# A change to a kernel

A Trainium2 kernel in Tile. Each change is traced through the code before it is run; then its result is given, and at the end why.

## The inputs

From the reference program:

~~~python
D_MODEL = 1024
BATCH = 1
SEQ = 2048
DEPTH = 1
HEAD_DIM = 64
N_HEADS = D_MODEL // HEAD_DIM
N_SB_HEADS = N_HEADS // 2
N_CA_HEADS = N_HEADS - N_SB_HEADS
D_SB = N_SB_HEADS * HEAD_DIM
D_CA = N_CA_HEADS * HEAD_DIM
D_IN = 3 * D_SB + 3 * D_CA
D_FF = 4 * D_MODEL
CHUNK = 64
LEFT_CHUNKS = 8
BAND = (LEFT_CHUNKS + 1) * CHUNK
REL_CLIP = 128
N_REL = 2 * REL_CLIP + 1
Q_BLOCK = 128
EPS = 1e-6
NEG_INF = -1e30
kernel_name = "hybrid_stickbreak_chunkrel_adaln_encoder"
_drawn_inputs = setup_inputs
def setup_inputs(seed: int = 0) -> dict:
    key = jax.random.key(seed)
    ks = jax.random.split(key, 16)
    f32 = jnp.float32
    x = jax.random.normal(ks[0], (BATCH, SEQ, D_MODEL), f32)
    c = jax.random.normal(ks[1], (BATCH, D_MODEL), f32)
    g_norm1 = 1.0 + 0.01 * jax.random.normal(ks[2], (DEPTH, D_MODEL), f32)
    w_in = jax.random.normal(ks[3], (DEPTH, D_MODEL, D_IN), f32) * D_MODEL ** -0.5
    g_q = 1.0 + 0.01 * jax.random.normal(ks[4], (DEPTH, HEAD_DIM), f32)
    g_k = 1.0 + 0.01 * jax.random.normal(ks[5], (DEPTH, HEAD_DIM), f32)
    rel_bias = 0.1 * jax.random.normal(ks[6], (DEPTH, N_CA_HEADS, N_REL), f32)
    w_o = jax.random.normal(ks[7], (DEPTH, D_MODEL, D_MODEL), f32) * D_MODEL ** -0.5
    g_norm2 = 1.0 + 0.01 * jax.random.normal(ks[8], (DEPTH, D_MODEL), f32)
    w1 = jax.random.normal(ks[9], (DEPTH, D_MODEL, D_FF), f32) * D_MODEL ** -0.5
    w2 = jax.random.normal(ks[10], (DEPTH, D_FF, D_MODEL), f32) * D_FF ** -0.5
    w_ada = jax.random.normal(ks[11], (DEPTH, D_MODEL, 6 * D_MODEL), f32) * (0.5 * D_MODEL ** -0.5)
    b_ada = 0.01 * jax.random.normal(ks[12], (DEPTH, 6 * D_MODEL), f32)
    return {"x": x, "c": c, "g_norm1": g_norm1, "w_in": w_in, "g_q": g_q, "g_k": g_k,
            "rel_bias": rel_bias, "w_o": w_o, "g_norm2": g_norm2, "w1": w1, "w2": w2,
            "w_ada": w_ada, "b_ada": b_ada}
def setup_inputs(seed=0):
    import zlib
    import numpy as np
    out = dict(_drawn_inputs(seed))
    spreads = {}
    factors = {'g_norm1': 8.0, 'g_q': 8.0, 'g_k': 8.0, 'rel_bias': 8.0, 'g_norm2': 8.0, 'b_ada': 3.443}
    for name, (base, spread) in spreads.items():
        noise = np.random.default_rng([zlib.crc32(name.encode()), seed]).standard_normal(out[name].shape)
        drawn = base * np.exp(spread * noise) if base else spread * noise
        out[name] = __import__('jax').numpy.asarray(drawn.astype(out[name].dtype))
    for name, factor in factors.items():
        out[name] = (out[name] * factor).astype(out[name].dtype)
    return out
~~~

## The kernel

This version passes the check below. Parts that the changes do not touch are left out, as marked.

~~~python
from contextlib import ExitStack
from itertools import product
import concourse.bass as bass
import concourse.tile as tile
from concourse import mybir
from concourse.masks import make_identity
from concourse._compat import with_exitstack
F32 = mybir.dt.float32
F32R = mybir.dt.float32r
BF16 = mybir.dt.bfloat16
AF = mybir.ActivationFunctionType
ALU = mybir.AluOpType
AX = mybir.AxisListType
PSUM = bass.MemoryType.PSUM
DRAM = bass.MemoryType.DRAM
P = 128
S = 2048
D = 1024
HD = 64
NH = 8
DFF = 4096
KT = D // P
TB = 512
NTB = S // TB
CW = 256
NEG = -1e30
EPS = 1e-6
class Ordered:
    def __init__(self, tc, eng):
        self.tc, self.eng = tc, eng
    def __getattr__(self, name):
        f = getattr(self.eng, name)
        return lambda *x, **y: self.tc.keep_in_program_order(f(*x, **y))
class Banks:
    def __init__(self, *homes):
        self.homes = list(homes)
    def tile(self, shape, dtype, tag, name):
        pl, tag, bufs = self.homes.pop(0)
        self.homes.append((pl, tag, bufs))
        return pl.tile(shape, dtype, tag=tag, name=name, bufs=bufs)
class Later:
    def __init__(self):
        self.jobs = []
    def add(self, ticks, job):
        self.jobs.append([ticks, job])
    def tick(self):
        for j in self.jobs:
            j[0] -= 1
        now = [j for j in self.jobs if j[0] <= 0]
        self.jobs = [j for j in self.jobs if j[0] > 0]
        for j in now:
            j[1]()
    def flush(self):
        while self.jobs:
            self.jobs.pop(0)[1]()
@with_exitstack
def encoder_kernel(ctx, tc, xT, c, g1, g2, w_in, w_rest, gqk, bias, w_o, w1, w2, w_ada, b_ada, out):
    nc = tc.nc
    act, dve, pool, sp = nc.scalar, nc.vector, nc.gpsimd, nc.sync
    pe = Ordered(tc, nc.tensor)
    osp = Ordered(tc, nc.sync)
    WIN = 640
    cpool = ctx.enter_context(tc.tile_pool(name="cpool", bufs=1))
    dram = ctx.enter_context(tc.tile_pool(name="dram", bufs=1, space=DRAM))
    rp = ctx.enter_context(tc.tile_pool(name="rp", bufs=2))
    rows = {}
    ring = ctx.enter_context(tc.tile_pool(name="ring", bufs=3))
    padr = ctx.enter_context(tc.tile_pool(name="padr", bufs=1, side="right"))
    padr.tile([P, 56], F32, tag="pad", name="padr")
    pz = ctx.enter_context(tc.tile_pool(name="pz", bufs=4, space=PSUM))
    zb, db = (pz, "z", 4), (pz, "ps", 2)
    dense = Banks(db)
    hx = ctx.enter_context(ExitStack())
    hxp = hx.enter_context(tc.tile_pool(name="hxp", bufs=KT))
    def scratch(name, shape, *counts):
        return {i: dram.tile(shape, F32, name=name + "_".join(map(str, i))) for i in product(*map(range, counts))}
    scr_q = scratch("scr_q", [P, 2, TB], 2, NTB, NH // 2)
    scr_k = scratch("scr_k", [2, P, TB], 2, NTB, NH // 2)
    scr_v = scratch("scr_v", [NH // 2, P, TB // P, 2 * HD], 2, NTB, 2)
    scr_m = scratch("scr_m", [P, 2, TB], NTB, KT)
    scr_x = scratch("scr_x", [P, TB], NTB, KT)
    scr_w = scratch("scr_w", [P, KT, 2, CW], 4)
    scr_wv = scratch("scr_wv", [P, KT, 2, TB], 2)
    scr_wo = scratch("scr_wo", [P, 2, KT, P], KT)
    scr_b = scratch("scr_b", [P, WIN], NH)
    scr_h = dram.tile([P, KT, 2, TB], F32, name="scr_h")
    ident = cpool.tile([P, P], F32, name="ident")
    make_identity(nc, ident)
    identb = cpool.tile([P, P], BF16, name="identb")
    dve.tensor_copy(identb, ident)
    maskb = cpool.tile([P, P], BF16, name="maskb")
    pool.memset(maskb, 0.0)
    pool.affine_select(
        out=maskb, in_=maskb, pattern=[[1, P]], base=0, channel_multiplier=-1,
        compare_op=ALU.is_gt, fill=NEG,
    )
    ones = cpool.tile([P, P], F32, name="ones")
    pool.memset(ones, 1.0)
    zero = cpool.tile([P, 1], F32, name="zero")
    pool.memset(zero, 0.0)
    mhalf = cpool.tile([P, 2 * NH], F32, name="mhalf")
    pool.memset(mhalf, -0.5)
    gcol = cpool.tile([P, 2, KT], F32, name="gcol")
    gqk_sb = cpool.tile([P, 2], F32, name="gqk_sb")
    gqk_s = cpool.tile([P, 2], F32, name="gqk_s")
    bcol = cpool.tile([P, 6 * KT], F32, name="bcol")
    mod = cpool.tile([P, 6 * KT], F32, name="mod")
    aff = cpool.tile([P, 2, KT], F32, name="aff")
    cols = cpool.tile([P, 184], F32, name="cols")
    pool.memset(cols, 0.0)
    small = {t: [cols[:, 8 * (4 * i + j) : 8 * (4 * i + j) + 1] for j in range(4)] for i, t in enumerate(("m0", "m1", "l", "r"))}
    def column(tag):
        small[tag].append(small[tag].pop(0))
        return small[tag][-1]
    later = Later()
    def split(hi, lo, src, lo_eng=None):
        act.copy(hi, src)
        (lo_eng or dve).tensor_tensor(lo, src, hi.bitcast(F32), op=ALU.subtract)
    def rsqrt(y, v, t):
        n = v.shape[-1]
        pool.tensor_tensor(y, v, mhalf[:, :n], op=ALU.pow)
        pool.tensor_tensor(t, y, y, op=ALU.mult)
        pool.tensor_tensor(t, t, v, op=ALU.mult)
        pool.tensor_scalar(t, t, -0.5, 1.5, op0=ALU.mult, op1=ALU.add)
        pool.tensor_tensor(y, y, t, op=ALU.mult)
    def norm_sums(pl, src, tg, eng=None):
        acc = pl.tile([P, TB], F32, tag="nsa", name=f"nsa{tg}")
        for k in range(KT):
            x = src(k)
            if k == 0:
                act.activation(acc, x, AF.Square)
                continue
            sq = pl.tile([P, TB], F32, tag="nsq", name=f"nsq{tg}_{k}")
            act.activation(sq, x, AF.Square)
            (eng or dve).tensor_tensor(acc, acc, sq, op=ALU.add)
        return acc
    def norm_columns(pp, acc, tg):
        pv = pp.tile([P, TB], F32, tag="ps", name=f"pv{tg}")
        for i in range(4):
            pe.matmul(pv[:, i : i + 1], acc[:, i * P : (i + 1) * P], ones[:, 0:1], start=True, stop=True)
        return pv
    def norm_powers(pl, pv, tg):
        v = pl.tile([P, 4], F32, tag="nv", name=f"nv{tg}")
        dve.tensor_scalar(v, pv[:, 0:4], 1.0 / D, EPS, op0=ALU.mult, op1=ALU.add)
        y = pl.tile([P, 4], F32, tag="ny", name=f"ny{tg}")
        t = pl.tile([P, 4], F32, tag="nt", name=f"nt{tg}")
        rsqrt(y, v, t)
        return y
    def norm_diagonal(pl, y, tg):
        dg = pl.tile([P, 4, P], F32, tag="ndg", name=f"ndg{tg}", bufs=1)
        dve.tensor_tensor(
            dg, ident.unsqueeze(1).to_broadcast([P, 4, P]), y.unsqueeze(2).to_broadcast([P, 4, P]), op=ALU.mult
        )
        return dg
    def norm_rstd(pl, pp, acc, tg, meanwhile=None):
        y = norm_powers(pl, norm_columns(pp, acc, tg), tg)
        if meanwhile:
            meanwhile()
        return norm_diagonal(pl, y, tg)
    def norm_spread(pp, dg, tg):
        pr = pp.tile([P, TB], F32, tag="ps", name=f"pr{tg}")
        for i in range(4):
            pe.matmul(pr[:, i * P : (i + 1) * P], ones, dg[:, i, :], start=True, stop=True)
        return pr
    def norm_apply(which, x, k, dst, pl, tg):
        j = 3 * which * KT + k
        a, b = aff[:, which, k : k + 1], mod[:, j : j + 1]
        hi, lo = dst[k][:, 0, :], dst[k][:, 1, :]
        act.activation(x, x, AF.Identity, scale=a, bias=b)
        split(hi, lo, x)
    def mm3(ps, st_hi, st_lo, mv_hi, mv_lo, first, last, more=False):
        pe.matmul(ps, st_hi, mv_hi, start=first, stop=False, skip_group_check=more)
        pe.matmul(ps, st_hi, mv_lo, start=False, stop=False, skip_group_check=more)
        pe.matmul(ps, st_lo, mv_hi, start=False, stop=last, skip_group_check=more)
    def store_qk(kind, ca, ps, st, pair, tb, g=None):
        if g is None:
            split(st[:, 0, :], st[:, 1, :], ps)
        else:
            act.activation(st[:, 0, :], ps, AF.Copy, scale=g)
            dve.scalar_tensor_tensor(st[:, 1, :], ps, g, st[:, 0, :].bitcast(F32), op0=ALU.mult, op1=ALU.subtract)
        at = (ca, tb, pair)
        sp.dma_start(scr_k[at].rearrange("l d t -> d l t") if kind else scr_q[at], st.bitcast(F32))
    stores, drain = [], []
    def residual(g, n, ps, xr):
        dve.scalar_tensor_tensor(xr, ps, mod[:, 2 * KT + n : 2 * KT + n + 1], xr, op0=ALU.mult, op1=ALU.add)
        stores.append(lambda: sp.dma_start(scr_x[g, n], xr))
# ... lines 187 to 192 left out
    pa, er = ctx.enter_context(ExitStack()), ctx.enter_context(ExitStack())
    if True:
        xp = er.enter_context(tc.tile_pool(name="xp", bufs=KT + 2, side="right"))
        adaw = er.enter_context(tc.tile_pool(name="adaw", bufs=4, side="right"))
        hp = er.enter_context(tc.tile_pool(name="hp", bufs=1, side="right"))
        np_ = pa.enter_context(tc.tile_pool(name="np_", bufs=2))
        padn = pa.enter_context(tc.tile_pool(name="padn", bufs=1))
        padn.tile([P, 32], F32, tag="pad", name="padn")
        stp = pa.enter_context(tc.tile_pool(name="stp", bufs=6))
        wp = pa.enter_context(tc.tile_pool(name="wp", bufs=WT))
        ppc = er.enter_context(tc.tile_pool(name="ppC", bufs=1, space=PSUM))
# ... lines 204 to 234 left out
        def weight_parts(key, m):
            f, p = key
            w = w_tile(f"{f}_{p}_{m}")
            wts.setdefault(key, []).append(w)
# ... lines 239 to 265 left out
        def project(key, tb, ht, last):
# ... lines 267 to 287 left out
            for tt in range(4):
                ps = pp.tile([P, TB], F32, tag="ps", name=f"pt{nm}_{tt}")
# ... lines 290 to 298 left out
                if kind == 2:
                    if tt % 2 == 0:
                        svs = [
                            stp.tile([P, NH // 2, 2, 2, HD], F32R, tag="st", name=f"sv{nm}_{tt}_{hf}") for hf in range(2)
                        ]
                    for hf, sv in enumerate(svs):
                        half = ps[:, hf * CW : (hf + 1) * CW].rearrange("p (h d) -> p h d", d=HD)
# ... lines 306 to 316 left out
                dve.tensor_reduce(v, sq.rearrange("p (h d) -> p h d", d=HD), axis=AX.X, op=ALU.add)
                dve.tensor_scalar(v, v, 1.0 / HD, EPS, op0=ALU.mult, op1=ALU.add)
# ... lines 319 to 321 left out
                def scale(tt=tt, ps=ps, y=y):
                    q = stp.tile([P, TB], F32, tag="qh", name=f"qh{nm}_{tt}", bufs=6)
                    qh.append(q)
                    dve.tensor_tensor(
                        q.rearrange("p (h d) -> p h d", d=HD), ps.rearrange("p (h d) -> p h d", d=HD),
                        y.unsqueeze(2).to_broadcast([P, NH, HD]), op=ALU.mult,
                    )
                scales.append([0, scale])
                if tt == 3:
                    def turn(n):
                        pt = pq.tile([P, TB], F32, tag="ps", name=f"px{nm}_{n}")
                        for i in range(4):
                            pe.transpose(pt[:, i * P : (i + 1) * P], qh[i][:, n * P : (n + 1) * P], ident)
                        store_qk(kind, 1, pt, stage(f"{nm}_{n}"), n, tb, gqk_s[:, kind : kind + 1])
# ... lines 336 to 347 left out
        def prepare_bias(h):
            b = stp.tile([P, WIN], F32, tag="bg", name=f"b{h}", bufs=2)
            sp.dma_start(b, bias[h])
            def rest():
                pool.memset(b[0:HD, WIN - HD :], NEG)
                pool.memset(b[HD:P, 0:HD], NEG)
# ... lines 354 to 365 left out
        def load_x(tb, q=None):
            xts[tb] = []
            for k in range(KT):
                xt = xp.tile([P, TB], F32, tag="xt", name=f"xt{tb}_{k}")
                (q or sp).dma_start(xt, xT[k * P : (k + 1) * P, tb * TB : (tb + 1) * TB])
                xts[tb].append(xt)
        def start_norm(tb, wait, more):
            tg = f"a{tb}"
            acc = norm_sums(np_, lambda k: xts[tb][k], tg)
            def second():
                dg = norm_rstd(np_, pq, acc, tg)
# ... lines 377 to 397 left out
        act.activation(cg[:, 0:1], zero, AF.Sigmoid)
# ... lines 399 to 404 left out
        def load_first(k):
            if k % 2 == 0:
                wraw.append(ring.tile([P, 2, 3, CW], F32, tag="r8", name=f"wf{k}"))
# ... lines 408 to 416 left out
        acc = norm_sums(np_, lambda k: xts[3][k], "a3")
# ... lines 418 to 420 left out
        dg = norm_rstd(np_, pq, acc, "a3", lambda: ada_column(KT, adas[KT]))
# ... lines 422 to 497 left out
                start_norm(1, 5, 3)
            if (job, n) == ((0, 10, 2), 0):
                norms.flush()
                end_norm(1, h_tile(1))
                load_x(0)
                behind.add(2, lambda: start_norm(0, 3, 2))
            if (job, n) == ((1, 6, 1), 2):
                norms.flush()
                end_norm(0, h_tile(0))
            if (job, n) == ((1, 6, 0), 1):
                sp.dma_start(scr_h, whole[0].bitcast(F32))
        def run_job(n):
            nonlocal credit
            key, t = jobs[n][:2], jobs[n][2]
            last = n + 1 == len(jobs) or jobs[n + 1][:2] != key
            load_raws()
            if last and key != keys[-1]:
                after = keys[keys.index(key) + 1]
                coming.extend((after, m) for m in range(len(wts.get(after, ())), count[after]))
            bank = project(key, t, hts[t], last)
            for b in range(2 if key[1] < 4 else 4):
                hook(jobs[n], b)
                next(bank)
                behind.tick()
                norms.tick()
                later.tick()
                credit += (2.4 if key[0] else 1.65) if key[1] > 3 else 1.0 * key[0]
                while todo and credit > 0:
                    cost, job = todo.pop(0)
                    job()
                    credit -= cost
            for _ in bank:
                pass
            assert not coming
        for n in range(len(jobs) - 1):
            run_job(n)
        for _, job in todo:
            job()
        todo.clear()
        behind.flush()
        affine(1)
    er.close()
    ph = ctx.enter_context(ExitStack())
    if True:
        kp0 = ph.enter_context(tc.tile_pool(name="kp0", bufs=3, side="right"))
        zp = ph.enter_context(tc.tile_pool(name="zp", bufs=6, side="right"))
        zw = ph.enter_context(tc.tile_pool(name="zw", bufs=12, side="right"))
        ppo = ctx.enter_context(tc.tile_pool(name="ppo", bufs=2, space=PSUM))
        ab = (ppo, "acc", 2)
        ldq = osp
        sp = nc.sync
        def load_q(ca, h, g):
            q = kp0.tile([P, 2, TB], F32R, tag="q", name=f"q{ca}_{h}_{g}")
            r = (h % 2) * HD
            for dup in range(2):
                ldq.dma_start(q[dup * HD : (dup + 1) * HD, :, :].bitcast(F32), scr_q[ca, g, h // 2][r : r + HD])
            return q
        def load_k(ca, h, tb, n, nm):
            k = (kp1 if ca else kp0).tile([P, n * TB], F32R, tag=f"k{ca}", name=f"k{ca}_{h}_{nm}")
            r = (h % 2) * HD
            for i in range(n):
                for l in range(2):
                    ldq.dma_start(
                        k[l * HD : (l + 1) * HD, i * TB : (i + 1) * TB].bitcast(F32),
                        scr_k[ca, tb + i, h // 2][l, r : r + HD],
                    )
            return k
        def load_v(ca, h, tb, n, nm):
            v = (kp1 if ca else kp0).tile([P, n * TB // P, 2 * HD], F32R, tag=f"v{ca}", name=f"v{ca}_{h}_{nm}", bufs=3 if ca == 0 else 2)
            for i in range(n):
                ldq.dma_start(
                    v[:, i * 4 : i * 4 + 4].bitcast(F32),
                    scr_v[ca, tb + i, h // 4][h % 4],
                )
            return v
        def finish(u):
            r = (u.h % 2) * HD
            q = HD - r
            if u.h % 2 == 0:
                pend["o"] = op.tile([P, TB], F32, tag="o", name=f"o{u.nm}")
            o = pend["o"]
            tmp = op.tile([P, TB], F32, tag="otmp", name=f"otmp{u.nm}")
            act.copy(tmp[r : r + HD, :], u.acc[q : q + HD, :])
            dve.tensor_tensor(o[r : r + HD, :], u.acc[r : r + HD, :], tmp[r : r + HD, :], op=ALU.add)
            if u.h % 2:
                soon.append(lambda: keep(u, o))
        def keep(u, o):
            os = op.tile([P, 2, TB], F32R, tag="os", name=f"os{u.nm}", bufs=1)
            split(os[:, 0, :], os[:, 1, :], o, pool)
            q = act if u is units[-1] else sp
            q.dma_start(scr_m[u.g, u.ca * 4 + u.h // 2], os.bitcast(F32))
            if u.ca and u.h == NH - 1 and u.g > 0:
                filler.append(Filler(outproj, u.g))
        pend = {}
        class Unit:
            def __init__(self, h, g, first, last):
                self.h, self.g, self.first, self.last = h, g, first, last
                self.nm = f"{self.ca}_{h}_{g}"
                self.ws = []
                self.wt = {}
            def transposes(self, j):
                kb, q0, q1 = self.blocks[j]
                nm = f"{self.nm}_{kb}"
                wt = pz.tile([P, TB], F32, tag="z", name=f"wt{nm}")
                for qi in range(q0, q1):
                    pe.transpose(wt[:, qi * P : (qi + 1) * P], self.weights(qi, kb), ident)
                self.wt[j] = wt
            def parts(self, j):
                kb, q0, q1 = self.blocks[j]
                nm = f"{self.nm}_{kb}"
                wt = self.wt[j]
                wh = wtp.tile([P, TB], F32R, tag="wth", name=f"wth{nm}")
                wl = wtp.tile([P, TB], F32R, tag="wtl", name=f"wtl{nm}")
                cols = slice(q0 * P, q1 * P)
                split(wh[:, cols], wl[:, cols], wt[:, cols])
                self.wt[j] = (wh, wl, cols, kb)
            def values(self, j):
                if j == 0 and self.first:
                    pend["acc"] = ppo.tile([P, TB], F32, tag="acc", name=f"acc{self.nm}")
                self.acc = pend["acc"]
                wh, wl, cols, kb = self.wt.pop(j)
                end = self.last and j == len(self.blocks) - 1
                pe.matmul(self.acc[:, cols], self.v[:, kb, :], wh[:, cols], start=self.first and j == 0, stop=False)
                pe.matmul(self.acc[:, cols], self.v[:, kb, :], wl[:, cols], start=False, stop=end)
                if end:
                    soon.append(lambda: finish(self))
        class SB(Unit):
            ca = 0
            def __init__(self, h, g, c):
                self.c = c
                super().__init__(h, g, c == g, c == NTB - 1)
                self.nm += f"_{c}"
                self.diag = c == g
                self.weight = 0.7 if self.diag else 1.0
                self.blocks = [(kb, 0, kb + 1 if self.diag else 4) for kb in (3, 2, 1, 0)]
            def load(self):
                if self.first:
                    pend["q"] = load_q(0, self.h, self.g)
                    pend["last"] = [None] * 4
                self.q = pend["q"]
                self.carry = pend["last"]
                self.k = load_k(0, self.h, self.c, 1, f"{self.g}_{self.c}")
            def load_values(self):
                self.v = load_v(0, self.h, self.c, 1, f"{self.g}_{self.c}")
            def scores(self, qi):
                nm = f"{self.nm}_{qi}"
                c0 = qi * P if self.diag else 0
                n = TB - c0
# ... lines 646 to 652 stand in the diff
                nm = f"{self.nm}_{qi}"
                c0 = qi * P if self.diag else 0
                n = TB - c0
                z = self.z
                b = zw.tile([P, TB], F32, tag="w", name=f"b{nm}")
                pt = zp.tile([P, TB + 1], F32, tag="p", name=f"p{nm}")
                act.activation(b[:, :n], z[:, :n], AF.Sigmoid, scale=0.125)
                act.activation(z[:, :n], z[:, :n], AF.Sigmoid, scale=-0.125)
                before = ones[:, 0:1] if self.diag else self.carry[qi]
                pool.tensor_copy(pt[:, 0:1], before)
                dve.tensor_tensor_scan(
                    pt[:, 1 : n + 1], z[:, :n], zero.to_broadcast([P, n]), 1.0 if self.diag else before,
                    op0=ALU.mult, op1=ALU.add,
                )
                pool.tensor_tensor(b[:, :n], b[:, :n], pt[:, :n], op=ALU.mult)
                self.carry[qi] = pt[:, n : n + 1]
                self.ws.append((b, c0))
            def soft2(self, qi):
                pass
            def weights(self, qi, kb):
                w, c0 = self.ws[qi]
                return w[:, kb * P - c0 : (kb + 1) * P - c0]
        class CA(Unit):
            ca = 1
            def __init__(self, h, g):
                super().__init__(h, g, True, True)
                self.weight = 0.9 * (1 if g < NTB - 1 else 0.75)
                self.nk = min(2 * TB, S - g * TB)
                order = [3] + [kb for kb in (4, 2, 1, 0, 5, 6, 7) if kb < self.nk // P]
                self.blocks = [(kb, max(0, kb - 4), min(4, kb + 1)) for kb in order]
            def load(self):
                h, g, nk = self.h, self.g, self.nk
                self.q = load_q(1, h, g)
                self.k = load_k(1, h, g, nk // TB, f"{g}")
                self.bt = op.tile([P, WIN], F32, tag="bias", name=f"bias{h}_{g}", bufs=2)
                n = min(WIN, nk)
                sp.dma_start(self.bt[:, :n], scr_b[h,][:, :n])
            def load_values(self):
                self.v = load_v(1, self.h, self.g, self.nk // TB, f"{self.g}")
            def size(self, qi):
                n = min(WIN, self.nk - qi * P)
                return n, min(n, TB)
            def scores(self, qi):
                nm = f"{self.nm}_{qi}"
                n, hn = self.size(qi)
                if qi == 0 and n > hn:
                    self.tails = pz.tile([P, TB], F32, tag="z", name=f"ct{nm}")
                    for i in range(STEPS):
                        t = self.tails[:, i * P : (i + 1) * P]
                        ks = slice(i * P + TB, i * P + WIN)
                        for l in range(2):
                            pe.matmul(t, self.q[:, l, i * P : (i + 1) * P], self.k[:, ks], start=l == 0, stop=l == 1)
                self.z = z = pz.tile([P, TB], F32, tag="z", name=f"cz{nm}")
                ks = slice(qi * P, qi * P + hn)
                for l in range(2):
                    pe.matmul(z[:, :hn], self.q[:, l, qi * P : (qi + 1) * P], self.k[:, ks], start=l == 0, stop=l == 1)
            def tail(self, qi):
                nm = f"{self.nm}_{qi}"
                n, hn = self.size(qi)
                s = zp.tile([P, WIN], F32, tag="p", name=f"s{nm}")
                m = 3e38
                if n > hn:
                    m = column("m0")
                    t = self.tails[:, qi * P : (qi + 1) * P]
                    dve.tensor_tensor_reduce(s[:, hn:n], t, self.bt[:, hn:n], -1.0, 3e38, ALU.add, ALU.min, m)
                self.sm[qi] = (s, m)
            def soft1(self, qi):
                nm = f"{self.nm}_{qi}"
                n, hn = self.size(qi)
                if qi == 0:
                    self.sm = {}
                    self.tail(0)
                self.s, m = self.sm.pop(qi)
                self.m = column("m1")
                dve.tensor_tensor_reduce(
                    self.s[:, :hn], self.z[:, :hn], self.bt[:, :hn], -1.0, m, ALU.add, ALU.min, self.m
                )
                if qi < STEPS - 1:
                    self.tail(qi + 1)
            def soft2(self, qi):
                nm = f"{self.nm}_{qi}"
                n = min(WIN, self.nk - qi * P)
                e = zw.tile([P, WIN], F32, tag="w", name=f"e{nm}")
                l = column("l")
                r = column("r")
                act.activation(e[:, :n], self.s[:, :n], AF.Exp, bias=self.m, scale=-1.0, accum_out=l)
                self.ws.append(e)
                def scale():
                    dve.reciprocal(r, l)
                    pool.tensor_tensor(e[:, :n], e[:, :n], r.to_broadcast([P, n]), op=ALU.mult)
                first.append(scale)
            def weights(self, qi, kb):
                return self.ws[qi][:, (kb - qi) * P : (kb - qi + 1) * P]
        RESTS = {"wait": 4, "start": 3}
        resident = {}
        svs = []
        turn = [0]
        class Filler:
# ... lines 751 to 754 left out
            def fetch(self, n):
                while len(self.tiles) < n:
                    pl = (hx2, hxp, hxp)[turn[0] % 3]
                    turn[0] += 1
                    for k in range(len(self.tiles), len(self.tiles) + KT // 2):
                        t = pl.tile([P, 2, TB], F32R, tag="hx", name=f"fx{turn[0]}_{k}")
                        sp.dma_start(t.bitcast(F32), self.src(k))
                        self.tiles.append(t)
# ... lines 763 to 766 left out
            def load(self):
                if self.loaders:
                    self.ws.append(self.loaders.pop(0)())
# ... lines 770 to 777 left out
        def fill_qkv(self, tb, ht, pieces):
# ... lines 779 to 808 left out
            for n, piece in enumerate(pieces):
# ... lines 810 to 814 left out
                for j in range(banks):
# ... lines 816 to 818 left out
                    for k in range(KT):
                        if j == banks - 1:
                            while coming and coming[0][0] <= k:
                                nxt.append(coming.pop(0)[1]())
# ... lines 823 to 831 left out
                    def keep():
                        if piece not in wide:
                            st = fp.tile([P, 2, TB], F32R, tag="st", name=f"st{nm}")
                            store_qk(piece // 2, 0, ps, st, piece % 2 * 2 + j, tb)
                        else:
                            if j % 2 == 0:
                                svs[:] = [
                                    fp.tile([P, NH // 2, 2, 2, HD], F32R, tag="st", name=f"sv{nm}_{hf}") for hf in range(2)
                                ]
                            for hf, sv in enumerate(svs):
                                half = ps[:, hf * CW : (hf + 1) * CW].rearrange("p (h d) -> p h d", d=HD)
                                split(sv[:, :, j % 2, 0, :], sv[:, :, j % 2, 1, :], half)
                                if j % 2:
                                    sp.dma_start(
                                        scr_v[piece // 6, tb, hf][:, :, j - 1 : j + 1, :].rearrange("h p t e -> p h (t e)"),
                                        sv.rearrange("p h t l d -> p h (t l d)").bitcast(F32),
                                    )
                        if j == banks - 1:
                            have.add((piece, tb))
                    yield keep
        def outproj(self, g):
# ... lines 853 to 862 left out
            for n in range(KT):
# ... lines 864 to 866 left out
                if n + 2 < KT:
                    ws.append(load(n + 2))
# ... lines 869 to 881 left out
        def finish_row(g, n, ps, xr):
# ... lines 883 to 888 left out
            def square():
                sq = rows[g] if n == 0 else op.tile([P, TB], F32, tag="otmp", name=f"sq{g}_{n}")
                act.activation(sq, xr, AF.Square)
                if n:
                    soon.append(lambda: add(sq))
            def add(sq):
                pool.tensor_tensor(rows[g], rows[g], sq, op=ALU.add)
                if n == KT - 1:
                    later.add(3, second)
            def second():
                pv = norm_columns(dense, rows[g], f"m{g}")
                def powers():
                    y = norm_powers(op, pv, f"m{g}")
                    later.add(2, lambda: spread(y))
                later.add(1, powers)
            def spread(y):
                dg = norm_diagonal(op, y, f"m{g}")
                later.add(2, lambda: third(dg))
            def third(dg):
                pr = dense.tile([P, TB], F32, tag="ps", name=f"prm{g}")
                for i in range(4):
                    pe.matmul(pr[:, i * P : (i + 1) * P], ones, dg[:, i, :], start=True, stop=True)
                later.add(1, lambda: dve.tensor_copy(rows[g], pr))
            if n == 0:
                rows[g] = rp.tile([P, TB], F32, tag="r", name=f"r{g}")
            soon.append(square)
        LAG = 8
        STEPS = 4
        AVLAG = 3
        CAP = 5
        units = []
        for g in range(NTB - 1, -1, -1):
            units += [SB(h, g, c) for h in range(NH) for c in range(g, NTB)]
            units += [CA(h, g) for h in range(NH)]
        have = set()
        filler = [Filler(fill_qkv, 1, hts[1], (2, 3, 10, 0, 1)), Filler(fill_qkv, 0, None, (2, 3, 4, 10, 0, 1))]
        work = 14 * 48.0 + 5 * KT * KT * 3 / 2
        weight = STEPS * sum(u.weight for u in units) + LAG * 0.6
        credit = 0.0
        rest = 0
        late, soon, first = [], [], []
        def fill(part, more=0):
            nonlocal credit, rest, work, weight
            credit = min(credit, CAP) + part * (work - credit) / (weight * 0.95) + more
            weight -= part
            rest = max(0, rest - 1)
            while credit >= 1 and filler and not rest:
                got = next(filler[0].gen, None)
                if got is None:
                    filler.pop(0)
                elif got == "ahead":
                    for f in filler[1:2]:
                        f.ahead()
                elif callable(got):
                    soon.append(got)
                    rest = 1
                elif got in RESTS:
                    rest = RESTS[got]
                else:
                    credit -= got
                    work -= got
        def force(f):
            got = next(f.gen, None)
            if callable(got):
                got()
            return None if got is None else callable(got)
        def load(u):
            need = (10,) if u.ca else (2, 3, 0, 1) + ((4,) if u.g == 0 else ())
            if u.g < 2:
                while not all((p, u.g) in have for p in need):
                    for job in soon:
                        job()
                    soon.clear()
                    force(filler[0])
            u.load()
        def value(u, j):
            u.values(j)
        VST = 2
        AHEAD = 2
        for u in units[:AHEAD]:
            load(u)
        run_job(len(jobs) - 1)
        units[0].scores(0)
        later.flush()
        pa.close()
        hx2 = hx.enter_context(tc.tile_pool(name="hx2", bufs=KT // 2))
        xrp = hx.enter_context(tc.tile_pool(name="xrp", bufs=3))
        kp1 = ph.enter_context(tc.tile_pool(name="kp1", bufs=3, side="right"))
        op = ph.enter_context(tc.tile_pool(name="op", bufs=2))
        pado = ph.enter_context(tc.tile_pool(name="pado", bufs=1))
        pado.tile([P, 80], F32, tag="pad", name="pado")
        fp = ph.enter_context(tc.tile_pool(name="fp", bufs=3))
        wtp = ph.enter_context(tc.tile_pool(name="wtp", bufs=4))
        ldq = sp
        steps = [(u, st) for u in units for st in range(STEPS)]
        turns = {STEPS * n: 4 if u.ca else 8 for n, u in enumerate(units) if n and u.ca != units[n - 1].ca}
        for i in range(len(steps) + LAG):
            if i % STEPS == 0:
                if i // STEPS + AHEAD < len(units):
                    load(units[i // STEPS + AHEAD])
            vi = i - VST
            if vi >= 0 and vi % STEPS == 0 and vi // STEPS < len(units):
                units[vi // STEPS].load_values()
            front, fs = steps[i] if i < len(steps) else (None, 0)
            back, bs = steps[i - LAG] if i >= LAG else (None, 0)
            done = list(soon)
            soon.clear()
            js = []
            if back is not None:
                nb = len(back.blocks)
                js = range(nb * bs // STEPS, nb * (bs + 1) // STEPS)
            for j in js:
                back.transposes(j)
            if front is not None:
                front.soft1(fs)
            while first:
                first.pop(0)()
            for j in js:
                back.parts(j)
                late.append((back, j))
            if front is not None:
                front.soft2(fs)
            for job in done:
                job()
            while len(late) > AVLAG:
                value(*late.pop(0))
            if i + 1 < len(steps):
                u, st = steps[i + 1]
                u.scores(st)
            fill(front.weight if front else 0.6, turns.get(i, 0))
            later.tick()
        for u, j in late:
            value(u, j)
        while soon:
            soon.pop(0)()
        later.flush()
    sp = osp
    drain.append(True)
    ph.close()
    NP = DFF // P // 2
    HK = KT // 2
    PRODUCTS = (1, 6, 5, 7, 2, 3, 4)
    scr_hid = scratch("scr_hid", [P, 2, TB], 2, 8, NP // 2)
    scr_s = scratch("scr_s", [P, 2, TB], 7, NP // 2)
    pm = ctx.enter_context(ExitStack())
    if True:
        opp = pm.enter_context(tc.tile_pool(name="opp", bufs=8, side="right"))
        tp = pm.enter_context(tc.tile_pool(name="tp", bufs=7, side="right"))
        spare = pm.enter_context(tc.tile_pool(name="spare", bufs=1, side="right"))
        accp = pm.enter_context(tc.tile_pool(name="accp", bufs=12, side="right"))
        hop = {k: pm.enter_context(tc.tile_pool(name=f"hop{k}", bufs=1, side="right")) for k in range(2)}
        np2 = pm.enter_context(tc.tile_pool(name="np2", bufs=2, side="right"))
        pp = Banks(zb, zb, ab, db, zb, zb, ab, db)
        def operand(src, nm, eng=None, dst=None):
            o = opp.tile([P, 2, TB], F32R, tag="op", name=f"op{nm}") if dst is None else dst
            split(o[:, 0, :], o[:, 1, :], src, eng)
            return o
        homes = [ring, ring, spare, ring]
        def raw_pair(shape, dtype, name):
            homes.append(homes.pop(0))
            return homes[-1].tile(shape, dtype, tag="r8", name=name)
        def column_sum(eng, out, a, b, op):
            eng.tensor_tensor(out, a, b, op=op)
            return out
        def temp(nm):
            return tp.tile([P, TB], F32, tag="t", name=f"t{nm}")
        def kept(nm):
            return accp.tile([P, TB], F32, tag="c", name=f"c{nm}")
        def bank(nm):
            return pp.tile([P, TB], F32, tag="ps", name=f"ps{nm}")
        steps, jobs = [], {}
        def at(n, job):
            jobs.setdefault(n, []).append(job)
        hops = {}
        def norm2(tb, step):
            acc = rp.tile([P, TB], F32, tag="r", name=f"r{tb}")
# ... lines 1065 to 1068 left out
            def add(k):
                x = xs.pop(k)
                act.activation(x if k else acc, x, AF.Square)
                if k:
                    dve.tensor_tensor(acc, acc, x, op=ALU.add)
            def second():
                dg = norm_rstd(np2, pp, acc, f"m{tb}")
                def third():
                    pr = bank(f"r{tb}")
                    for i in range(4):
                        pe.matmul(pr[:, i * P : (i + 1) * P], ones, dg[:, i, :], start=True, stop=True)
                    dve.tensor_copy(acc, pr)
                    rows[tb] = acc
# ... lines 1082 to 1133 left out
        class First(Step):
# ... lines 1135 to 1169 left out
            def run(self):
# ... lines 1171 to 1189 left out
                if i == 2:
# ... lines 1191 to 1193 left out
                    self.keep(1, d["c11"])
                if i == 3:
                    c12 = self.hidden(column_sum(dve, d["v"], ps, d["v"], ALU.add))
                    def rest():
                        t1 = column_sum(dve, kept(f"a{nm}"), c12, d["c11"], ALU.subtract)
                        self.keep(5, t1)
                        d["t2"] = column_sum(dve, kept(f"b{nm}"), d["c22"], t1, ALU.subtract)
                        self.keep(6, d["t2"])
                        self.keep(7, column_sum(dve, c12, d["c22"], c12, ALU.subtract))
                    later.add(2, rest)
                if i == 4:
                    c21 = self.hidden(column_sum(dve, d["u"], ps, d["u"], ALU.add), 2)
                    def end():
                        self.keep(4, column_sum(dve, kept(f"e{nm}"), c21, d["t2"], ALU.subtract))
                        del First.pair[self.mb, self.j]
                    later.add(2, end)
            def hidden(self, c, i=None):
                act.activation(c, c, AF.Relu)
                act.activation(c, c, AF.Square)
                if i:
                    self.keep(i, c)
                return c
            def keep(self, i, src):
                sp.dma_start(scr_hid[self.mb, i, self.j // 2][:, self.j % 2, :], src)
        def second_sums(j, step):
            t = []
            def load():
                t.append(raw_pair([P, 2, 2, TB], F32, f"w2s_{j}"))
# ... lines 1222 to 1232 left out
        class Second(Step):
# ... lines 1234 to 1254 left out
            def run(self):
# ... lines 1256 to 1258 left out
                if i not in (1, 6, 5):
                    if j == NP // 2 - 1:
                        self.load_base()
                    if NP // 2 + 2 < j <= NP // 2 + 2 + HK:
                        self.base(j - NP // 2 - 3)
# ... lines 1264 to 1277 left out
            def base(self, n):
# ... lines 1279 to 1337 left out
        for mb in (1, 0):
            begin = len(steps)
            steps += [First(mb, j, i) for j in range(NP) for i in PRODUCTS]
            for j in range(NP):
                f = steps[begin + 7 * j]
                if mb:
                    second_sums(j, begin + 7 * j + 2)
                if j > mb:
                    at(begin + max(7 * j - 13, 2 if mb else -6), f.load)
                    at(begin + 7 * j - 9, f.fetch)
            if not mb:
                at(begin - 8, steps[begin].load)
# ... lines 1350 to 1358 left out
            for n in range(begin + 7 * NP, len(steps), 2):
# ... lines 1360 to 1387 left out
        hop.update({k: pm.enter_context(tc.tile_pool(name=f"hop{k}", bufs=1)) for k in (2, 3)})
# ... lines 1389 to 1451 left out
~~~

## The check

Each version is built for the chip and then run in the instruction-level simulator with its race detector on. The run must end, and the outputs must be finite and agree with the reference within bounds. A version can fail by a data race, a semaphore race, a deadlock, NaN or inf, wrong values, a read of memory that it has not written, or a refusal by the build. The simulator fills memory that was never written with NaN and refuses most reads of bytes that still belong to an earlier tile. Tile gives a tile its slot at its first write; tiles of one tag take their slots in the order in which the code first writes them, while other ready work may be reordered; a deadlock over slots is found when the kernel is built.

## Change 1, to the kernel above

~~~diff
--- before.py
+++ after.py
@@ -646,7 +646,8 @@
                 self.z = z = pz.tile([P, TB], F32, tag="z", name=f"z{nm}")
                 qs = slice(qi * P, (qi + 1) * P)
                 pe.matmul(z[:, :n], self.q[:, 0, qs], self.k[:, c0:], start=True, stop=False)
-                pe.matmul(z[:, :n], self.q[:, 1, qs], self.k[:, c0:], start=False, stop=not self.diag)
+                pe.matmul(z[:, :n], self.q[0:HD, 1, qs], self.k[0:HD, c0:], start=False, stop=False)
+                pe.matmul(z[:, :n], self.q[HD:, 1, qs], self.k[HD:, c0:], start=False, stop=not self.diag)
                 if self.diag:
                     pe.matmul(z[:, :P], identb, maskb, start=False, stop=True)
             def soft1(self, qi):
~~~

### Trace

1. The diff has one hunk, in `SB.scores`. The second matmul, over all 128 contraction rows of `self.q[:, 1, qs]` and `self.k[:, c0:]`, becomes two matmuls over partitions 0..63 and 64..127. All write `z[:, :n]`, a `z` tile of `pz`, one 2 KiB bank. The flag `stop=not self.diag` moves to the last one. No tag, semaphore, tile shape or DMA changes.

2. Who writes the operand bytes? `load_q` makes `q` as `[P, 2, TB]` and fills it with `q[dup * HD : (dup + 1) * HD, :, :]` for dup 0 and 1. So partitions 0..63 and 64..127 each hold the 64 head rows, hi and lo. `load_k` fills `k[l * HD : (l + 1) * HD, ...]`, so hi lies in 0..63 and lo in 64..127. Both new slices were fully read by the old matmul, and Tile tracks the same tiles. No unwritten read is added.

3. Shapes and start partitions: for qi = 0 on a diagonal unit, c0 = 0 and n = 512. The stationary operand is [64, 128], the moving one [64, 512], the output [128, 512]. For qi = 2, c0 = 256 and n = 256. For qi = 3, c0 = 384 and n = 128. Off the diagonal n = 512 always. Each pair starts at partition 0 or at partition 64 on both sides, legal row positions, and 512 fp32 fill exactly one bank. The operands stay F32R. No illegal operand shows.

4. Are the values kept? The old term is the sum over rows 0..127 of q_lo times k: q_lo·k_hi from the lower rows plus q_lo·k_lo from the upper. The two halves add the same products in two steps. The first matmul has `start=True`, which clears the bits of the bank; the later ones have `start=False` and accumulate. On the diagonal the mask matmul still closes with `stop=True`; off it, the second half closes. If each add lands intact, the numbers agree up to fp32 rounding.

5. What orders the two halves against each other? They are neighbours on TensorE:
`pe.matmul(z[:, :n], self.q[0:HD, 1, qs], ...)`
`pe.matmul(z[:, :n], self.q[HD:, 1, qs], ...)`
The first uses array rows 0..63, the second rows 64..127: disjoint row groups, hence two different row tiles of one tiling mode. The Trainium skill's TensorE page says that matmuls on different row groups run concurrently in the array, starting about 4 ns apart. With n = 512, streaming lasts hundreds of ns, so the two overlap almost entirely.

6. Is the overlap harmful on the output? Both write the same bank, the same partitions 0..127 and the same columns. The skill's PSUM page says different row tiles may not access one bank at the same time, and that two such writes into one bank and quadrant raise `PSUM_COLLISION` at 4 or more fp32 columns. The smallest n here is 128. Software has to synchronise them.

7. Does a line close this? `pe` is `Ordered`, whose wrapper calls `keep_in_program_order`. That fixes issue order on the TensorE queue only. Tile gives two TensorE instructions queue order and no semaphore, which is enough except across row tiles. In-order start and completion still leaves both in flight together. No matmul on shared rows lies between them, and no wait is printed. The suspicion stays open and becomes the finding.

8. Neighbours: the preceding hi matmul uses all 128 rows, as does the mask matmul with `identb`, so neither forms a separate pair of disjoint row tiles with a half. In `CA.scores` both matmuls also span every row. The reader side, `act.activation(b[:, :n], z[:, :n], ...)`, is another engine and Tile makes it wait for the last write. Slot order of tag `z` is unchanged, so no deadlock follows.

9. First trip: `units[0]` is `SB(0, 3, 3)`, and `units[0].scores(0)` meets the pair at once with n = 512; every later SB step repeats it. The one finding is an unsynchronised write pair from two row tiles into one PSUM bank. Values, operands and space hold up. What remains uncertain is whether the simulator's detector treats the TensorE pair as concurrent; if it runs them strictly in order, the sums come out right. The forecast is a data race, as a PSUM bank conflict, at the first stick-breaking score block.

Verdict before the run: it fails with a data race (chance of passing: 24 in 100).

### Result

The version failed with a data race.

~~~text
PsumBankConflict: PSUM bank conflict (core 0): PE WRITE(z0_0_3_3_0_3919) and the earlier PE WRITE(z0_0_3_3_0_3919) both use PSUM bank 5, partitions 0-31, and nothing orders them: the earlier instruction is PE instruction #1794 and engine PE is only synchronized with PE instructions through #1736. PSUM collision: two Tensor Engine matmuls from different row tiles (stationary operands at SBUF partitions 0 and 64, tiling mode 64x128) write the same PSUM bank quadrant (partitions 0-127 and 0-127) without ordering. The PE array runs different row tiles of one tiling mode concurrently; on trn2 this is NRT error 1004 (PSUM_COLLISION) at 4 or more fp32 columns per matmul and silently wrong sums at 1-2 columns.
Prior Instruction I-3921 :  PE Matmult out=[dt.float32@z0_0_3_3_0_3919_set:[[512, 128], [1, 512]]] in=[dt.float32r@k0_0_3_3_3746_set:[[512, 64], [1, 512]], dt.float32r@q0_0_3_3743_set+512:[[1024, 64], [1, 128]]] start_tensor_calc=False stop_tensor_calc=False tile_size=(64, 128) tile_position=(0, 0) 
Current Instruction I-3922 :  PE Matmult out=[dt.float32@z0_0_3_3_0_3919_set:[[512, 128], [1, 512]]] in=[dt.float32r@k0_0_3_3_3746_set+32768:[[512, 64], [1, 512]], dt.float32r@q0_0_3_3743_set+66048:[[1024, 64], [1, 128]]] start_tensor_calc=False stop_tensor_calc=False tile_size=(64, 128) tile_position=(64, 0) 
~~~

## Trying a fix

Steps 5 to 7 found this fault: `z0_0_3_3_0_3919` is written by the row tiles at partitions 0 and 64, mode 64x128, in bank 5. PE #1794 is unordered because PE is synchronized only through #1736. The repair tried here supplies a real wait between the halves.

~~~diff
--- before.py
+++ after.py
@@ -648,4 +648,6 @@
                 pe.matmul(z[:, :n], self.q[:, 0, qs], self.k[:, c0:], start=True, stop=False)
                 pe.matmul(z[:, :n], self.q[0:HD, 1, qs], self.k[0:HD, c0:], start=False, stop=False)
+                gate = self.q[:, 1, qi * P : qi * P + 1]
+                dve.tensor_copy(gate, gate.bitcast(F32))
                 pe.matmul(z[:, :n], self.q[HD:, 1, qs], self.k[HD:, c0:], start=False, stop=not self.diag)
                 if self.diag:
~~~

The one-column copy overwrites an operand of the first half and feeds the second, so VectorE waits for the first matmul and TensorE waits for the copy. That chain orders both writes. The copied value stays the same if it is already rounded to F32R, which its stored low part should be. No slot or space is added. The remaining risks are refusal of the in-place copy and a scheduling cycle; each older `z` reader is traced earlier, so a cycle seems unlikely. Chance of passing: 82 in 100.

The patched version passed the check.

The run confirms that a copy over one column of the stationary operand, ordered after the first half and before the second, ends the report; the patched version was not run on a chip. The patch cures the fault and keeps both halves. It gives up their overlap in the array and adds a VectorE copy to each `scores` call of `SB`, also ordered against other uses of that column. That the copied value is already rounded to F32R was not tested alone.

## Why change 1 failed

The deciding rule is in the message and in the Trainium skill's PSUM page: different row tiles of one tiling mode may run at once and may not write one bank and quadrant together. Before the change, the single low-part matmul spanned all 128 rows, so there was no pair of row tiles to order.

A chip would be harmed: the skill page measured error 1004 at 4 or more fp32 columns, and the smallest n here is 128. This kernel itself was not run on one.

The trace in hindsight. Steps 5 to 7 decided it and hold. The doubt in step 9, whether the detector treats the TensorE pair as concurrent, is settled: it does. The sums in step 4 would agree only if each add landed; with the halves ordered, the patched version passed the comparison with the reference. The finding rested on no left-out lines.

To carry over. When two matmuls fall on different row tiles of one tiling mode, as when a contraction is split into partition ranges, check that they do not write the same PSUM bank and quadrant without a real wait or an explicit drain between them; program order on TensorE does not separate them.
